# A change to a kernel

A Trainium2 kernel in Tile. Each change is traced through the code before it is run; then its result is given, and at the end why.

## The inputs

From the reference program:

~~~python
D_MODEL = 2048
BATCH = 1
SEQ = 256
DEPTH = 1
N_HEADS = 16
HEAD_DIM = D_MODEL // N_HEADS
N_KV_GROUPS = 4
GROUP_SIZE = N_HEADS // N_KV_GROUPS
Q_DIM = N_HEADS * HEAD_DIM
KV_DIM = N_KV_GROUPS * HEAD_DIM
CMP_LEN = 32
CMP_STRIDE = 16
SEL_BLOCK = 64
SEL_TOPN = 16
WINDOW = 512
Q_BLOCK = 64
SSM_CH = D_MODEL
SSM_GROUP = 16
SSM_NGROUPS = SSM_CH // SSM_GROUP
SSM_STATE = 64
DT_MIN = 1e-3
DT_MAX = 1e-1
D_FF = 4 * D_MODEL
EPS = 1e-6
NEG = -1e30
BIG = 1e6
PROJ_WIDTHS = [Q_DIM, KV_DIM, KV_DIM, KV_DIM, KV_DIM, KV_DIM, KV_DIM,
               3 * N_HEADS, SSM_CH, 2 * D_MODEL]
PROJ_COLS = sum(PROJ_WIDTHS)
PROJ_SPLITS = [int(v) for v in np.cumsum(PROJ_WIDTHS)[:-1]]
kernel_name = "hybrid_nsa_s5_gated_block"
~~~

The reference program's inputs, by name, type and shape:

~~~text
x: float32 [1, 256, 2048]
c: float32 [1, 2048]
w_ada: float32 [1, 2048, 12288]
b_ada: float32 [1, 12288]
g_mix: float32 [1, 2048]
w_in: float32 [1, 2048, 11312]
w_ck1: float32 [1, 32, 128, 128]
w_ck2: float32 [1, 128, 128]
pe_ck: float32 [1, 32, 128]
w_cv1: float32 [1, 32, 128, 128]
w_cv2: float32 [1, 128, 128]
pe_cv: float32 [1, 32, 128]
a_re: float32 [1, 128, 64]
a_im: float32 [1, 128, 64]
log_dt: float32 [1, 128]
b_re: float32 [1, 128, 64, 16]
b_im: float32 [1, 128, 64, 16]
c_re: float32 [1, 128, 16, 64]
c_im: float32 [1, 128, 16, 64]
d_skip: float32 [1, 2048]
w_glu: float32 [1, 2048, 2048]
b_glu: float32 [1, 2048]
w_out: float32 [1, 2048, 2048]
g_mlp: float32 [1, 2048]
w_up: float32 [1, 2048, 8192]
w_down: float32 [1, 8192, 2048]
g_final: float32 [2048]
~~~

## The kernel

This version passes the check below. Parts that the changes do not touch are left out, as marked.

~~~python
from contextlib import ExitStack
import numpy as np
import concourse.bass as bass
import concourse.tile as tile
from concourse import mybir
from concourse._compat import with_exitstack
FT = mybir.dt.float32
FR = mybir.dt.float32r
I32 = mybir.dt.int32
AF = mybir.ActivationFunctionType
OP = mybir.AluOpType
AX = mybir.AxisListType
D = 2048
SEQ = 256
NH = 16
HD = 128
EPS = 1e-6
MAGIC = 12582912.0
C_Q, C_KC, C_KS, C_VS, C_KW, C_VW, C_GT, C_SSM, C_GA, C_GB = (
    0, 2048, 3072, 3584, 4096, 4608, 5120, 5168, 7216, 9264)
A_SH1, A_SC1, A_GT1, A_SH2, A_SC2, A_GT2 = (i * D for i in range(6))
RAW, HI, LO = 4, 3, 3
SPLIT = 2
ADA2 = [0, 16, 16, 16, 32, 16]
ADA_PE = (0, 1, 3, 4, 5)
SCAN_END = 0.4
ATTN_WAIT = 5
AS0, AS1 = 2, 13
FIN_GAP = 2
LD0, LD1, P10, P11, P1N, IDLE = 8, 12, 12, 8, 69, 3
J_P1, J_P1C = 1, 0
J_PROJ, J_GLU, J_OUT, J_UP, J_DOWN = 1, 1, (1, 2), 1, (1, 2)
UP_WAIT = 6
U2_AHEAD = 2
ST = 3
CM0, CM1 = 3, 12
EM0, EM1, U0, U1, KI = 1, 7, 9, 11, 12
STK = 0
XL, XO = 1, 0
YL = 3
NORM = 1
TB0, TB1 = 4, 20
CY = (1, 2, 1)
LD2, PB, P1A = 52, 40, 38
CL0, CL1 = -30, -5
W_GB, W_GLU, W_OUT = (2, 16), (6, 10), (8, 0)
SQD = 2
YS = 6
VA, VB, VC = 2, 8, 10
KX = 20
IDLE2 = 2
KY = 0
CHUNKS = [(0, 2), (2, 4), (4, 8), (8, 12), (12, 16)]
LEAD, TAIL = 1, 3
PASS = (2, 3, 0, 1)
def constants():
    m = np.zeros((128, 464), np.float32)
    m[:, 0:128] = np.eye(128, dtype=np.float32)
    causal = np.where(np.arange(128)[None, :] <= np.arange(128)[:, None], 0.0, -1e30)
    end = np.arange(16) * 16 + 31
    ok0 = (end[None, :] <= np.arange(128)[:, None]) & (np.arange(16) < 15)[None, :]
    ok1 = (end[None, :] <= 128 + np.arange(128)[:, None]) & (np.arange(16) < 15)[None, :]
    m[:, 128:144] = np.where(ok0, 0.0, -1e30)
    m[:, 144:272] = causal
    m[:, 272:400] = causal
    m[:, 400:416] = np.where(ok1, 0.0, -1e30)
    m[:, 416:432] = ok0
    m[:, 432:448] = ok1
    m[0::32, 448] = 1.0
    m[:, 449] = 1.0
    return m
@with_exitstack
def block_kernel(ctx, tc, cst_in, x, c, w_ada, b_ada, g_mix, w_in, w_ck1, w_ck2, pe_ck,
                 w_cv1, w_cv2, pe_cv, a_re, a_im, log_dt, b_re, b_im, c_re, c_im, d_skip,
                 w_glu, b_glu, w_out, g_mlp, w_up, w_down, g_final, out):
    nc = tc.nc
    V, A, PE = nc.vector, nc.scalar, nc.tensor
    cp = ctx.enter_context(tc.tile_pool(name="const", bufs=1))
    rp = ctx.enter_context(tc.tile_pool(name="regions", bufs=1))
    wp = ctx.enter_context(tc.tile_pool(name="weights", bufs=1))
    sp = ctx.enter_context(tc.tile_pool(name="staging", bufs=1))
    pp_ = ctx.enter_context(tc.tile_pool(name="psum", bufs=1, space=bass.MemoryType.PSUM))
    dp = ctx.enter_context(tc.tile_pool(name="scratch", bufs=1, space=bass.MemoryType.DRAM))
    def bank(tag):
        return pp_.tile([128, 512], FT, tag=tag, name=tag)
    def pair_bank():
        return pp_.tile([128, 2, 512], FT, tag="T12", name="T12")
    def stage():
        return sp.tile([128, 512], FT, tag="st", name="st", bufs=ST)
    def big4():
        return sp.tile([128, 1024], FT, tag="s4", name="s4", bufs=2)
    def region(tag, n):
        return rp.tile([128, n], FT, tag=tag, name=tag)
    def scratch(name, shape):
        return dp.tile(shape, FT, tag=name, name=name)
    def fr(ap):
        return ap.bitcast(FR)
    def copy(out, in_, scale=1.0):
        A.activation(out=out, in_=in_, func=AF.Copy, scale=scale)
    def tt(out, a, b, op):
        V.tensor_tensor(out=out, in0=a, in1=b, op=op)
    def ts(out, a, s1, op1, s2=None, op2=None):
        if s2 is None:
            V.tensor_scalar(out=out, in0=a, scalar1=s1, scalar2=None, op0=op1)
        else:
            V.tensor_scalar(out=out, in0=a, scalar1=s1, scalar2=s2, op0=op1, op1=op2)
    def stt(out, a, s, b, op0, op1):
        V.scalar_tensor_tensor(out=out, in0=a, scalar=s, in1=b, op0=op0, op1=op1)
    def split(src, hi, lo):
        copy(hi, src)
        tt(lo, src, hi.bitcast(FT), OP.subtract)
    cst = cp.tile([128, 464], FT, name="cst")
    ident = cst[:, 0:128]
# ... lines 114 to 120 left out
    cols1 = cp.tile([128, 128], FT, name="cols1")
    cols2 = cp.tile([128, 64], FT, name="cols2")
    gmix_c, bada_c = cols1[:, 16:32], cols1[:, 32:128]
    gmlp_c, bglu_c, dskip_c, gfin_c = (cols2[:, 16 * i:16 * i + 16] for i in range(4))
    cond = cp.tile([128, 16], FT, name="cond")
    s1 = cp.tile([128, 16], FT, name="s1")
    sh1 = cp.tile([128, 16], FT, name="sh1")
    ada2 = cp.tile([128, 64], FT, name="ada2")
    gt1_c, sh2_c, sc2_c, gt2_c = (ada2[:, 16 * i:16 * i + 16] for i in range(4))
    s2 = cp.tile([128, 16], FT, name="s2")
    hb = cp.tile([128, 16], FT, name="hb")
    rbc = cp.tile([128, 256], FT, name="rbc")
    lam = cp.tile([128, 2, 64], FT, name="lam")
    l2r = cp.tile([128, 64], FT, name="l2r")
    l2i = cp.tile([128, 2, 64], FT, name="l2i")
    gates = cp.tile([128, 2, 48], FT, name="gates")
    small = cp.tile([128, 8], FT, name="small")
    ru = region("RU", 8192)
    uh = fr(ru[:, 0:4096]).rearrange("p (k t) -> p k t", k=16)
    ul = fr(ru[:, 4096:8192]).rearrange("p (k t) -> p k t", k=16)
    rx = region("RX", 16384)
    xT = rx[:, 0:4096].rearrange("p (k t) -> p k t", k=16)
    part = [rx[:, 4096 + 2048 * g:6144 + 2048 * g] for g in range(4)]
    tmp = rx[:, 12288:16384]
    rb = [region("RB0", 4096), region("RB1", 4096)]
    rs = region("RS", 4096)
    d_xT = scratch("d_xT", [128, 16, 256])
    d_kc = scratch("d_kc", [128, 64])
# ... lines 149 to 157 left out
    now = [0]
    def defer(n, fn):
        later.setdefault(now[0] + n, []).append(fn)
    def raw_tile():
        return wp.tile([128, 1024], FT, tag="raw", name="raw", bufs=RAW)
    def hi_tile():
        return wp.tile([128, 1024], FR, tag="hi", name="hi", bufs=HI)
    def lo_tile():
        return wp.tile([128, 1024], FR, tag="lo", name="lo", bufs=LO)
    class Unit:
        joint = lo_first = False
        def __init__(self, srcs, run, gemm=True, xprep=None, width=1024):
            self.srcs, self.do, self.gemm, self.xprep, self.width = srcs, run, gemm, xprep, width
        def load(self):
            self.raw = raw_tile()
            for view, src in self.srcs:
                nc.sync.dma_start(out=view(self.raw), in_=src)
        def prep(self):
            if self.gemm:
                w = self.width
                self.hi = hi_tile()[:, :w]
                copy(self.hi, self.raw[:, :w])
        def prep_lo(self):
            if self.gemm:
                w = self.width
                self.lo = lo_tile()[:, :w]
                tt(self.lo, self.raw[:, :w], self.hi.bitcast(FT), OP.subtract)
            if self.xprep:
                self.xs = self.xprep()
    def run_units(bgs):
# ... lines 188 to 193 left out
        def run_next():
            u = ready.pop(0)
            u.do(u)
        for i, u in enumerate(units):
# ... lines 198 to 204 left out
            if u.gemm:
                ready.append(u)
                while len(ready) > SPLIT or any(r.joint for r in ready[:-1]):
                    run_next()
            else:
# ... lines 210 to 216 left out
            for b in bgs:
                if b["start"] <= i:
                    if b.get("tick"):
                        span, at = b["end"] - b["start"] + 1, i - b["start"] + 1
                    else:
                        b.setdefault("from", count - 1)
                        span, at = max(1, gemms[min(b["end"], n - 1)] - b["from"]), count - b["from"]
                    want = min(b["total"], -(-b["total"] * at // span))
                    while b["done"] < want:
# ... lines 226 to 233 left out
        for i in sorted(later):
            for fn in later.pop(i):
                fn()
    def gemm_pass(src, col0, kts, ncol, k_first, k_last, xs, banks, finish, xprep=None, halves=None,
                  joint=1):
        per = 1024 // ncol
        nb = ncol // 256
        made, held = {}, []
        out_units = []
        def src_of(kt0):
            if halves is None:
                if per == 1:
                    return [(lambda r: r, src[kt0 * 128:(kt0 + 1) * 128, col0:col0 + ncol])]
                v = src[kt0 * 128:(kt0 + per) * 128, col0:col0 + ncol].rearrange("(k p) n -> p k n", p=128)
                return [(lambda r: r.rearrange("p (k n) -> p k n", k=per), v)]
            return [((lambda r, j=j: r[:, 512 * j:512 * j + 512]),
                     src[kt0 * 128:(kt0 + 1) * 128, h:h + 512]) for j, h in enumerate(halves)]
        def run(u, kt0):
            if kt0 == kts[0]:
                made["b"] = [bank(t) for t in banks]
            held.append((u, kt0))
            end = kt0 + per - 1 == kts[-1]
            if not end and len(kts) // per - kts.index(kt0) // per <= joint:
                return
            for j in range(ncol // 128):
                o = made["b"][j // 2][:, (j % 2) * 256:(j % 2) * 256 + 256]
                for w, k0 in held:
                    for t in range(per):
                        kt = k0 + t
                        xh, xl = w.xs if w.xprep else (xs[0][:, kt, :], xs[1][:, kt, :])
                        at = slice(t * ncol + j * 128, t * ncol + j * 128 + 128)
                        first, last = kt == kts[0], kt == kts[-1]
                        PE.matmul(out=o, lhsT=w.hi[:, at], rhs=xh, start=first and j % 2 == 0, stop=False,
                                  skip_group_check=True)
                        PE.matmul(out=o, lhsT=w.hi[:, at], rhs=xl, start=False, stop=False, skip_group_check=True)
                        PE.matmul(out=o, lhsT=w.lo[:, at], rhs=xh, start=False, stop=last, skip_group_check=True)
                if end and j % 2 == 1:
                    finish(j // 2, made["b"][j // 2])
            held.clear()
        for kt0 in kts[::per]:
            units_kt = Unit(src_of(kt0), lambda u, k=kt0: run(u, k),
                            xprep=(lambda k=kt0: xprep(k)) if xprep else None)
            units_kt.joint = joint > 1 and kt0 + per - 1 == kts[-1]
            out_units.append(units_kt)
        return out_units
    BA = ["A0", "A1", "A2", "A3"]
    chunks = CHUNKS
    def four_k(off, t0, n=256):
        return [(lambda r: r.rearrange("p (k n) -> p k n", k=4),
                 w_ada[0, t0 * 128:(t0 + 4) * 128, off:off + n].rearrange("(k p) n -> p k n", p=128))]
    def matvec4(ps, raw, t0):
        r = raw.rearrange("p (k n) -> p k n", k=4)
        for t in range(4):
            q = 32 * t
            PE.matmul(out=ps[q:q + 32, :], lhsT=cond[:, t0 + t:t0 + t + 1].to_broadcast([128, 32]),
                      rhs=r[:, t, :], start=t0 == 0, stop=t0 == 12, tile_position=(0, q), skip_group_check=True)
    def ada1_units(ci):
        k0, k1 = chunks[ci]
        w = (k1 - k0) * 128
        res = []
        for vi, off in enumerate((A_SC1, A_SH1)):
            hold = {}
            for c0 in range(0, w, 256):
                for t0 in range(0, 16, 4):
                    def run(u, t0=t0, c0=c0, vi=vi, hold=hold):
                        if t0 == 0 and c0 == 0:
                            hold["ps"] = bank("T0" if vi == 0 else "T3")
                        matvec4(hold["ps"][:, c0:c0 + 256], u.raw, t0)
                        if t0 == 12 and c0 + 256 == w:
                            st = stage()
                            copy(st[:, :w], hold["ps"][:, :w])
                            defer(1, lambda: ada1_cols(ci, vi, st))
                    res.append(Unit(four_k(off + k0 * 128 + c0, t0), run, gemm=False))
        return res
    def ada1_cols(ci, vi, st):
        k0, k1 = chunks[ci]
        n = k1 - k0
        ps = bank("T0" if vi == 0 else "T3")
        for j in range(n):
            PE.matmul(out=ps[:, j:j + 1], lhsT=st[:, j * 128:j * 128 + 128], rhs=sel, start=True, stop=True)
        if vi == 0:
            tt(s1[:, k0:k1], ps[:, :n], bada_c[:, 16 + k0:16 + k1], OP.add)
            stt(s1[:, k0:k1], s1[:, k0:k1], 1.0, gmix_c[:, k0:k1], OP.add, OP.mult)
        else:
            tt(sh1[:, k0:k1], ps[:, :n], bada_c[:, k0:k1], OP.add)
            for k in range(k0, k1, 2):
                defer(NORM * (k - k0) // 2, lambda k=k: norm_to(xT, s1, sh1, uh, ul, (k, k + 1)))
    def norm_to(src, s, sh, hi, lo, kts, row=rbc):
        t = {}
        for kt in kts:
            if (kt - kts[0]) % 2 == 0:
                st = stage()
                t[kt], t[kt + 1] = st[:, 0:256], st[:, 256:512]
            stt(t[kt], src[:, kt, :], s[:, kt:kt + 1], row, OP.mult, OP.mult)
            A.activation(out=hi[:, kt, :], in_=t[kt], func=AF.Identity, bias=sh[:, kt:kt + 1], scale=1.0)
        for kt in kts:
            stt(lo[:, kt, :], t[kt], sh[:, kt:kt + 1], hi[:, kt, :].bitcast(FT), OP.add, OP.subtract)
    un = {}
    def first_pass_units(ci):
        k0, k1 = chunks[ci]
        res = []
        for g in PASS:
            def finish(b, ps, g=g):
                acc = part[g][:, b * 512:(b + 1) * 512]
                if ci == 0:
                    copy(acc, ps)
                elif ci < len(chunks) - 1 or g < 3:
                    tt(acc, ps, acc, OP.add)
                else:
                    st = stage()
                    tt(st, ps, acc, OP.add)
                    A.dma_start(out=d_k[:, 2 * b:2 * b + 2, :], in_=st.rearrange("p (k t) -> p k t", k=2))
            kw = dict(halves=(C_KS, C_KW)) if g == 3 else {}
            col0 = (C_SSM, C_SSM + 1024, C_KC, 0)[g]
            res += gemm_pass(w_in[0], col0, list(range(k0, k1)), 1024, True, True, (uh, ul), BA, finish, joint=J_P1 if ci >= J_P1C else 1, **kw)
        return res
    def merge(a, b, lead=LEAD, tail=TAIL):
        res = a[:lead]
        a = a[lead:]
        ia = 0
        for ib, u in enumerate(b):
            res.append(u)
            want = min(len(a), (ib + 1) * len(a) // (len(b) - tail))
            res += a[ia:want]
            ia = want
        return res
    xt_done = {}
    def prelude():
        r1 = stage()[:, 0:128]
        nc.sync.dma_start(out=r1[0:16], in_=c.rearrange("o (k p) -> (o k) p", p=128))
        A.dma_start(out=r1[16:32], in_=g_mix.rearrange("o (k p) -> (o k) p", p=128))
        nc.sync.dma_start(out=r1[32:128], in_=b_ada.rearrange("o (k p) -> (o k) p", p=128))
        A.dma_start(out=cst, in_=cst_in)
        xs = rs.rearrange("p (t d) -> p t d", t=2)
        for t in range(2):
            nc.sync.dma_start(out=xs[:, t, :], in_=x[0, t * 128:(t + 1) * 128, :])
        r2 = stage()[:, 0:128]
        for i, a in enumerate((g_mlp, b_glu, d_skip)):
            nc.gpsimd.dma_start(out=r2[16 * i:16 * i + 16], in_=a.rearrange("o (k p) -> (o k) p", p=128))
        nc.gpsimd.dma_start(out=r2[48:64], in_=g_final.rearrange("(k p) -> k p", p=128))
        ps = bank("A0")
        PE.transpose(ps[:, 0:128], r1, ident)
        V.tensor_copy(out=cols1, in_=ps[:, 0:128])
        A.activation(out=cond, in_=cols1[:, 0:16], func=AF.Silu)
        return xs, r2
    def x_chain(xs, r2):
        tmp_sq = tmp[:, 0:2048]
        for t in range(2):
            for k in range(0, 16, 4):
                ps = bank(BA[(k // 4) % 4])
                for j in range(4):
                    PE.transpose(ps[:, j * 128:j * 128 + 128], xs[:, t, (k + j) * 128:(k + j + 1) * 128], ident)
                V.tensor_copy(out=xT[:, k:k + 4, t * 128:t * 128 + 128], in_=ps.rearrange("p (k t) -> p k t", k=4))
                if k == 4:
                    A.activation(out=tmp_sq, in_=xs[:, t, :], func=AF.Square, accum_out=small[:, t:t + 1])
                    yield
            yield
        ts(small[:, 0:2], small[:, 0:2], 1.0 / D, OP.mult, EPS, OP.add)
        rstd(small[:, 2:4], small[:, 0:2], small[:, 4:6])
        yield
        rms_row(bank("A0"))
        ps = bank("A1")
        PE.transpose(ps[:, 0:64], r2[0:64, :], ident[0:64, 0:64])
        V.tensor_copy(out=cols2, in_=ps[:, 0:64])
        ts(hb, bglu_c, 0.5, OP.mult)
        yield
    def keep_x():
        nc.gpsimd.dma_start(out=d_xT, in_=xT)
        yield
    def rstd(o, ssum, t):
        A.activation(out=t, in_=ssum, func=AF.Sqrt)
        V.reciprocal(out=o, in_=t)
        stt(t, o, -0.5, o, OP.mult, OP.mult)
        tt(t, t, ssum, OP.mult)
        stt(o, t, 1.5, o, OP.add, OP.mult)
    def v_exp(o, src, s):
        k, r, p, k1, k2 = s[:5]
        ts(r, src, -104.0, OP.max, 89.0, OP.min)
        ts(k, r, 1.44269504088896341, OP.mult, MAGIC, OP.add)
        ts(k, k, MAGIC, OP.subtract)
        stt(r, k, -0.693359375, r, OP.mult, OP.add)
        yield
        stt(r, k, 2.12194440e-4, r, OP.mult, OP.add)
        ts(p, r, 1.9875691500e-4, OP.mult, 1.3981999507e-3, OP.add)
        for cf in (8.3334519073e-3, 4.1665795894e-2, 1.6666665459e-1, 5.0000001201e-1):
# ... lines 419 to 441 left out
    def s5_loads():
        nc.sync.dma_start(out=ldt, in_=log_dt[0].rearrange("(q g) -> q g", g=2))
        nc.sync.dma_start(out=are, in_=a_re[0].rearrange("(q g) p -> q (g p)", g=2))
        nc.sync.dma_start(out=aim, in_=a_im[0].rearrange("(q g) p -> q (g p)", g=2))
        yield
    def s5_loads2():
        for i, a in enumerate((c_re, c_im)):
            nc.sync.dma_start(out=rcw[:, i], in_=a[0])
            yield
        for i, a in enumerate((b_re, b_im)):
            nc.sync.dma_start(out=rbw[:, i, :], in_=a[0].rearrange("(q g) p c -> q (g p c)", g=2))
            yield
    def s5_prep():
# ... lines 455 to 466 left out
        ts(n, n, MAGIC, OP.subtract)
        stt(r, n, -1.5703125, ait, OP.mult, OP.add)
        stt(r, n, -4.837512969970703125e-4, r, OP.mult, OP.add)
        yield
        stt(r, n, -7.54978995489188216e-8, r, OP.mult, OP.add)
        tt(r2, r, r, OP.mult)
        ts(s, r2, -1.9515295891e-4, OP.mult, 8.3321608736e-3, OP.add)
# ... lines 474 to 485 left out
        tt(co, co, r2, OP.mult)
        stt(co, r2, -0.5, co, OP.mult, OP.add)
        ts(co, co, 1.0, OP.add)
        yield
        ts(q, n, 0.25, OP.mult, -0.375, OP.add)
        ts(q, q, MAGIC, OP.add)
        ts(q, q, MAGIC, OP.subtract)
        stt(n, q, -4.0, n, OP.mult, OP.add)
        yield
        sg_s, sg_c, od, ev = (sc[:, 18 + i] for i in range(4))
# ... lines 496 to 546 left out
    def wait(n):
        for _ in range(n):
            yield
    def s5_operands():
# ... lines 551 to 556 left out
        def half():
            turn[0] += 1
            return pb[:, turn[0] % 2, :]
        ps = half()
# ... lines 561 to 563 left out
        coef = cp.tile([128, 2, 64], FT, tag="t1", name="coef")
# ... lines 565 to 599 left out
        def cmul(o, z, w):
            wr, wi = (w[:, i, :].unsqueeze(2).to_broadcast([128, 64, 16]) for i in range(2))
            for i, op in enumerate((OP.subtract, OP.add)):
                tt(o[i], z[i], wr, OP.mult)
                yield from wait(CY[0])
                tt(t4, z[1 - i], wi, OP.mult)
                yield from wait(CY[1])
                tt(o[i], o[i], t4, op)
                yield from wait(CY[2])
# ... lines 609 to 619 left out
        un["k0"] = cp.tile([128, 512], FT, tag="k0", name="k0")
# ... lines 621 to 671 left out
    def s5_keep():
        for i in range(4):
            nc.sync.dma_start(out=d_c[:, 2 + i // 2, 1024 * (i % 2):1024 * (i % 2) + 1024],
                                in_=tmp[:, 1024 * i:1024 * i + 1024])
            yield
    def s5_channels():
        un["r"] = region("RS", 4096)
        un["u"] = un["r"].rearrange("p (k a c) -> p k a c", k=16, a=2)
        for k in range(16):
            copy(un["u"][:, k], rx[:, 4096 + 256 * k:4352 + 256 * k].rearrange("p (c a) -> p a c", a=2))
            if k % 4 == 3:
                yield
# ... lines 684 to 686 left out
        def load(c4):
            stk = big4().rearrange("p (k w c) -> p k w c", k=4, w=2)
            for w in range(2):
                for h in range(2):
                    for a in range(2):
                        (nc.gpsimd if STK == 0 else nc.sync if STK == 1 else A).dma_start(out=stk[64 * h + 32 * a:64 * h + 32 * a + 32, :, w, :],
                                            in_=u[64 * w + 32 * h:64 * w + 32 * h + 32, 4 * c4:4 * c4 + 4, a, :])
            return stk
        un["stk"] = [load(0), load(1)]
        yield
        def go():
            yield from e_steps(un["stk"], load, u, bl)
        un["E"] = go()
    def e_steps(stks, load, u, bl):
        un["X"] = region("RX", 16384)
        X = un["X"].rearrange("p (c r q) -> p c r q", r=2, q=64)
# ... lines 703 to 725 left out
    def s5_scan():
        X = un["Xv"]
        t1 = cp.tile([128, 2, 64], FT, name="t1", tag="t1", bufs=1)
        t2 = cp.tile([128, 2, 64], FT, name="t2", tag="t2", bufs=1)
        lr = l2r.unsqueeze(1).to_broadcast([128, 2, 64])
        for k in range(1, 128):
            p = X[:, k - 1]
            tt(t1, p, lr, OP.mult)
            tt(t2, p[:, ::-1, :], l2i, OP.mult)
            tt(t1, t1, X[:, k], OP.add)
            tt(X[:, k], t1, t2, OP.add)
            yield
    def s5_matrices(i):
        r = region(f"RB{i}", 4096)
        un.setdefault("c", {})[i] = r.rearrange("p (r q n) -> p r q n", r=2, q=64)
        for n in range(0, 4096, 1024):
            nc.sync.dma_start(out=r[:, n:n + 1024],
                              in_=d_c[:, 2 * i + n // 2048, n % 2048:n % 2048 + 1024])
            yield
    def s5_outputs():
        cm = un["c"]
        X, u, k0 = un["Xv"], un["u"], un["k0"]
        turned = {}
        def turn(ct):
            t = sp.tile([128, 1024], FT, tag="xs", name="xs", bufs=2).rearrange("p (r q c) -> p r q c", r=2, q=4)
            for r_ in range(2):
                copy(t[:, r_], X[:, :, r_, 4 * ct:4 * ct + 4].rearrange("p c q -> p q c"))
            turned[ct] = t
        for ct in range(16):
# ... lines 755 to 783 left out
    def vs_units():
        made = {}
        def run(u, kt):
            if kt == 0:
                made["b"] = [bank(t) for t in BA]
            lo = u.lo
            for t in range(2):
                xh, xl = uh[:, kt, t * 128:t * 128 + 128], ul[:, kt, t * 128:t * 128 + 128]
                for s in range(2):
                    o = made["b"][2 * t + s]
                    at = slice(512 * s, 512 * s + 512)
                    PE.matmul(out=o, lhsT=xh, rhs=u.hi[:, at], start=kt == 0, stop=False)
                    PE.matmul(out=o, lhsT=xl, rhs=u.hi[:, at], start=False, stop=False)
                    PE.matmul(out=o, lhsT=xh, rhs=lo[:, at], start=False, stop=kt == 15)
                    if kt == 15:
                        st = stage()
                        copy(st, o)
                        A.dma_start(out=d_v[:, t, s, :], in_=st)
# ... lines 802 to 804 left out
    def gate_unit():
        def run(u):
            ps = bank("T0")
            h3 = u.hi.rearrange("p (k n) -> p k n", n=48)
            l3 = u.lo.rearrange("p (k n) -> p k n", n=48)
            for kt in range(16):
                o = ps[0:48, 0:256]
                PE.matmul(out=o, lhsT=h3[:, kt], rhs=uh[:, kt, :], start=kt == 0, stop=False)
                PE.matmul(out=o, lhsT=h3[:, kt], rhs=ul[:, kt, :], start=False, stop=False)
                PE.matmul(out=o, lhsT=l3[:, kt], rhs=uh[:, kt, :], start=False, stop=kt == 15)
            st = stage()
            A.activation(out=st[0:48, 0:256], in_=ps[0:48, 0:256], func=AF.Tanh, scale=0.5)
            def fin():
                p2 = bank("T0")
                for t in range(2):
                    PE.transpose(p2[:, 48 * t:48 * t + 48], st[0:48, t * 128:t * 128 + 128], ident[0:48, 0:48])
                ts(gates.rearrange("p i n -> p (i n)"), p2[:, 0:96], 0.5, OP.mult, 0.5, OP.add)
            defer(1, fin)
# ... lines 823 to 825 left out
    def wide_stage():
        if "r" not in spare:
            spare["r"] = region("RB1", 4096)
        spare["n"] += 1
        at = 512 * (spare["n"] % 8)
        return spare["r"][:, at:at + 512]
    def proj_units(col0, dst, kt0, func, scale, wide):
        res = []
        for g in range(2):
            def finish(b, ps, g=g):
                st = wide_stage() if wide else stage()
                A.activation(out=st, in_=ps, func=func, scale=scale)
                k = kt0 + g * 8 + 2 * b
                A.dma_start(out=dst[:, k:k + 2, :], in_=st.rearrange("p (k t) -> p k t", k=2))
            res += gemm_pass(w_in[0], col0 + 1024 * g, list(range(16)), 1024, True, True, (uh, ul), BA, finish, joint=J_PROJ)
        return res
    def ada2_units(vec, half, tag):
        off = (A_GT1, A_SH2, A_SC2, A_GT2)[vec] + 1024 * half
        hold = {}
        def run(u, kt):
            if kt == 0:
                hold["a"] = big4()
                ts(hold["a"], u.raw, cond[:, 0:1], OP.mult)
            else:
                stt(hold["a"], u.raw, cond[:, kt:kt + 1], hold["a"], OP.mult, OP.add)
            if kt == 15:
                defer(FIN_GAP, fin1)
        def fin1():
            ps = bank(tag)
            for i in range(2):
                PE.matmul(out=ps[32 * i:32 * i + 32, :], lhsT=ones32, rhs=hold["a"][:, 512 * i:512 * i + 512],
                          start=True, stop=True, tile_position=(0, 32 * i))
            hold["s"] = stage()
            copy(hold["s"][0:64], ps[0:64, :])
            defer(FIN_GAP, fin2)
        def fin2():
            ps = bank(tag)
            for j in range(4):
                PE.transpose(ps[:, 64 * j:64 * j + 64], hold["s"][0:64, 128 * j:128 * j + 128], ident[0:64, 0:64])
            k0 = 16 * vec + 8 * half
            bk = 32 + 16 * vec + 8 * half
            tt(ada2[:, k0:k0 + 8].rearrange("p (h j) -> p h j", h=2),
               ps[:, 0:256].rearrange("p (j h n) -> p h j n", j=4, h=2)[:, :, :, 0],
               bada_c[:, bk:bk + 8].rearrange("p (h j) -> p h j", h=2), OP.add)
            if vec == 2 and half == 1:
                stt(s2, sc2_c, 1.0, gmlp_c, OP.add, OP.mult)
        return [Unit([(lambda r: r, w_ada[0, kt * 128:(kt + 1) * 128, off:off + 1024])],
                     lambda u, k=kt: run(u, k), gemm=False) for kt in range(16)]
    def ada2_pe_units(vec, quarter):
        off = (A_GT1, A_SH2, A_SC2, A_GT2)[vec] + 512 * quarter
        hold = {}
        def run(u, j, half):
            hold[half] = u.raw
            if half == 0:
                return
            if j == 0:
                hold["s"] = big4()[:, 0:512]
            ps = bank("T3")
            for kt in range(16):
                r = hold[kt // 8].rearrange("p (k n) -> p k n", k=8)
                q = 32 * (kt % 4)
                PE.matmul(out=ps[q:q + 32, 0:128], lhsT=cond[:, kt:kt + 1].to_broadcast([128, 32]),
                          rhs=r[:, kt % 8, :], start=kt < 4, stop=kt >= 12, tile_position=(0, q))
            copy(hold["s"][:, 128 * j:128 * j + 128], ps[:, 0:128])
            if j == 3:
                defer(1, fin)
        def fin():
            ps = bank("T3")
            for j in range(4):
                PE.transpose(ps[:, 128 * j:128 * j + 128], hold["s"][:, 128 * j:128 * j + 128], ident)
            k0 = 16 * vec + 4 * quarter
            V.tensor_reduce(out=ada2[:, k0:k0 + 4], in_=ps.rearrange("p (j g n) -> p j g n", j=4, g=4)[:, :, :, 0],
                            axis=AX.X, op=OP.add)
            tt(ada2[:, k0:k0 + 4], ada2[:, k0:k0 + 4], bada_c[:, 32 + k0:36 + k0], OP.add)
            if vec == 2 and quarter == 3:
                stt(s2, sc2_c, 1.0, gmlp_c, OP.add, OP.mult)
# ... lines 902 to 905 left out
    at = {}
    def attn_setup():
# ... lines 908 to 917 left out
        vc = cp.tile([128, 512], FT, tag="k0", name="vc")
# ... lines 919 to 932 left out
    def load_tb():
        for g in range(4):
            hs_ = slice(4 * g, 4 * g + 4)
            nc.sync.dma_start(out=at["tB"][:, hs_, :], in_=d_g[:, 16 + 4 * g:20 + 4 * g, :])
            yield
# ... lines 938 to 947 left out
        ps = bank("T0")
# ... lines 949 to 964 left out
    def compress_units():
        hold = {}
        res = []
        for l0 in range(0, 32, 8):
            for s, w in enumerate((w_ck1, w_cv1)):
                def run(u, l0=l0, s=s):
                    hold[s] = u
                    if s == 0:
                        return
                    if l0 == 0:
                        hold["ps"] = bank("T0")
                    ps = hold["ps"]
                    for l in range(l0, l0 + 8):
                        for i in range(2):
                            wl = hold[i].raw.rearrange("p (l e) -> p l e", l=8)[:, l - l0, :]
                            v, o = l // 16, l % 16
                            xs_ = cz["t"][:, i, v, o].rearrange("p g n -> p (g n)")
                            PE.matmul(out=ps[64 * i:64 * i + 60, 0:128], lhsT=xs_, rhs=wl, start=l == 0, stop=l == 31,
                                      tile_position=(0, 64 * i), skip_group_check=True)
                    if l0 == 24:
                        fin1()
                res.append(Unit([(lambda r: r.rearrange("p (l e) -> p l e", l=8),
                                  w[0, l0:l0 + 8].rearrange("l d e -> d l e"))], run, gemm=False))
        def fin1():
            hid = czr[:, 512:640]
            V.memset(hid, 0.0)
            for i in range(2):
                A.activation(out=hid[64 * i:64 * i + 60, :], in_=hold["ps"][64 * i:64 * i + 60, 0:128],
                             func=AF.Gelu_apprx_tanh)
            hv = czr[:, 768:896].rearrange("p (g n) -> p g n", g=4)
            V.memset(czr[:, 640:960], 0.0)
            defer(1, lambda: fin2(hid, hv))
        def fin2(hid, hv):
            ht = czr[:, 640:768]
            kc = czr[:, 896:960].rearrange("p (g n) -> p g n", g=4)
            ps = bank("T0")
            PE.transpose(ps[:, 0:128], hid, ident)
            V.tensor_copy(out=ht[:, 0:60], in_=ps[:, 0:60])
            V.tensor_copy(out=hv[:, :, 0:15], in_=ps[:, 64:124].rearrange("p (g n) -> p g n", g=4))
            defer(1, lambda: fin3(ht, hv, kc))
        def fin3(ht, hv, kc):
            ps = bank("T0")
            PE.matmul(out=ps[:, 0:60], lhsT=cz["w2"][:, 0:128], rhs=ht[:, 0:60], start=True, stop=True)
            V.tensor_copy(out=kc[:, :, 0:15], in_=ps[:, 0:60].rearrange("p (g n) -> p g n", g=4))
            nc.gpsimd.dma_start(out=d_kc, in_=czr[:, 896:960])
            ps = bank("T3")
            for g in range(4):
                PE.matmul(out=ps[0:32, 128 * g:128 * g + 128], lhsT=hv[:, g, :], rhs=cz["w2"][:, 128:256],
                          start=g == 0, stop=True, skip_group_check=True)
            vc = czr[0:32, 960:1472]
            copy(vc, ps[0:32, :])
            A.dma_start(out=d_vc, in_=vc)
        return res
    def attention():
        fa = at["free"]
        P = [fa[:, 832 * i:832 * i + 832] for i in range(2)]
        PT = [fa[:, 1664:2688]] * 2
# ... lines 1022 to 1025 left out
        S = {}
        def scores(h):
            g = h // 4
            S0, S1 = bank("T0"), pair_bank()
            PE.matmul(out=S0[:, 0:272], lhsT=q[:, h, 0:128], rhs=K[:, g, 0:272], start=True, stop=True)
            PE.matmul(out=S1[:, 0, 0:272], lhsT=q[:, h, 128:256], rhs=K[:, g, 0:272], start=True, stop=True)
            PE.matmul(out=S1[:, 1, 16:272], lhsT=q[:, h, 128:256], rhs=K[:, g, 272:528], start=True, stop=True)
            S["s"] = S0, S1
        def exps(h):
# ... lines 1035 to 1038 left out
            tt(S0[:, 0:272], S0[:, 0:272], m0, OP.add)
            V.tensor_reduce(out=mx[:, 0:1], in_=S0[:, 0:16], axis=AX.X, op=OP.max)
            V.tensor_reduce(out=mx[:, 1:3], in_=S0[:, 16:272].rearrange("p (s n) -> p s n", s=2), axis=AX.X, op=OP.max)
            tt(S1[:, 0, 0:16], S1[:, 0, 0:16], m1c, OP.add)
            ts(nm[:, 0:3], mx[:, 0:3], -1.0, OP.mult)
            tt(S1[:, 1, 16:272], S1[:, 1, 16:272], m0[:, 16:272], OP.add)
            V.tensor_reduce(out=mx[:, 3:4], in_=S1[:, 0, 0:16], axis=AX.X, op=OP.max)
            V.tensor_reduce(out=mx[:, 4:6], in_=S1[:, :, 16:272].rearrange("p b (s n) -> p s b n", s=2), axis=AX.XY, op=OP.max)
            ts(nm[:, 3:6], mx[:, 3:6], -1.0, OP.mult)
            A.activation(out=pc[:, 0, 0:16], in_=S0[:, 0:16], func=AF.Exp, bias=nm[:, 0:1])
            for s in range(2):
                A.activation(out=p[:, 128 * s:128 * s + 128], in_=S0[:, 16 + 128 * s:144 + 128 * s], func=AF.Exp,
                             bias=nm[:, 1 + s:2 + s], accum_out=su[:, 1 + s:2 + s])
            A.activation(out=pc[:, 1, 0:16], in_=S1[:, 0, 0:16], func=AF.Exp, bias=nm[:, 3:4])
            for s in range(2):
                A.activation(out=p[:, 256 + 256 * s:512 + 256 * s].rearrange("p (b n) -> p b n", b=2),
                             in_=S1[:, :, 16 + 128 * s:144 + 128 * s], func=AF.Exp,
                             bias=nm[:, 4 + s:5 + s], accum_out=su[:, 4 + s:5 + s])
        def weigh(h):
# ... lines 1058 to 1061 left out
            V.tensor_reduce(out=su.rearrange("p (i b) -> p i b", i=2)[:, :, 0], in_=pc[:, :, 0:16], axis=AX.X, op=OP.add)
            ts(su, su, 1e-30, OP.max)
            V.reciprocal(out=cf, in_=su)
            tt(cf.rearrange("p (i b) -> p i b", i=2), cf.rearrange("p (i b) -> p i b", i=2),
# ... lines 1066 to 1068 left out
            for s in range(2):
                A.activation(out=p[:, 128 * s:128 * s + 128], in_=p[:, 128 * s:128 * s + 128], func=AF.Copy,
                             scale=cf[:, 1 + s:2 + s])
                ts(p[:, 256 + 256 * s:512 + 256 * s], p[:, 256 + 256 * s:512 + 256 * s], cf[:, 4 + s:5 + s], OP.mult)
        def turn1(h):
            p, o = P[h % 2], PT[h % 2]
            ps = bank("T3")
            for s in range(2):
                PE.transpose(ps[:, 256 * s:256 * s + 128], p[:, 128 * s:128 * s + 128], ident)
                PE.transpose(ps[:, 256 * s + 128:256 * s + 256], p[:, 256 + 256 * s:384 + 256 * s], ident)
            copy(o[:, 0:512], ps)
        def turn2(h):
            p, o = P[h % 2], PT[h % 2]
            ps = bank("A2")
            for s in range(2):
                PE.transpose(ps[:, 128 * s:128 * s + 128], p[:, 384 + 256 * s:512 + 256 * s], ident)
            for i in range(2):
                PE.transpose(ps[0:32, 256 + 128 * i:384 + 128 * i], p[:, 768 + 32 * i:800 + 32 * i], ident)
            copy(o[:, 512:768], ps[:, 0:256])
            copy(o[0:32, 768:1024], ps[0:32, 256:512])
        def values(h):
            g = h // 4
            o = PT[h % 2]
            ps = bank("A3")
            hd = slice(128 * g, 128 * g + 128)
            PE.matmul(out=ps[:, 0:256], lhsT=vv[:, 0, 0, hd], rhs=o[:, 0:256], start=True, stop=False, skip_group_check=True)
            PE.matmul(out=ps[:, 0:256], lhsT=vv[:, 0, 1, hd], rhs=o[:, 256:512], start=False, stop=False, skip_group_check=True)
            PE.matmul(out=ps[:, 0:256], lhsT=at["vc"][0:32, g, :], rhs=o[0:32, 768:1024], start=False, stop=False, skip_group_check=True)
            PE.matmul(out=ps[:, 128:256], lhsT=vv[:, 1, 0, hd], rhs=o[:, 512:640], start=False, stop=False, skip_group_check=True)
            PE.matmul(out=ps[:, 128:256], lhsT=vv[:, 1, 1, hd], rhs=o[:, 640:768], start=False, stop=True, skip_group_check=True)
            stt(m[:, h, :], at["tA"][:, h, :], 1.0, ps[:, 0:256], OP.add, OP.mult)
        for h in range(NH + 1):
            if h < NH:
# ... lines 1102 to 1113 left out
    def glu_units():
        res = []
        ry = {}
        def xs_of(kt0):
            if "h" not in ry:
                ry["h"], ry["l"] = uh, ul
                ry["n"] = 0
            while ry["n"] < min(16, kt0 + 2):
                k = ry["n"]
                split(un["ys"][:, k, :], ry["h"][:, k, :], ry["l"][:, k, :])
                ry["n"] += 1
        un["split"] = xs_of
        class View:
            def __init__(self, key):
                self.key = key
            def __getitem__(self, i):
                xs_of(i[1] + YL)
                return ry[self.key][i]
        for g in range(4):
            def finish(b, ps, g=g):
                st = stage()
                ct = g * 4 + 2 * b
                for j in range(2):
                    A.activation(out=st[:, 256 * j:256 * j + 256], in_=ps[:, 256 * j:256 * j + 256], func=AF.Tanh,
                                 scale=0.5, bias=hb[:, ct + j:ct + j + 1])
                ys = un["ys"][:, ct:ct + 2, :].rearrange("p k t -> p (k t)")
                tb = at["tB"][:, ct:ct + 2, :].rearrange("p k t -> p (k t)")
                stt(st, st, 1.0, ys, OP.add, OP.mult)
                stt(tb, tb, 1.0, st, OP.add, OP.mult)
            us = gemm_pass(w_glu[0], 512 * g, list(range(16)), 512, True, True, (View("h"), View("l")), BA[:2], finish,
                           joint=J_GLU)
            res += us
        return res
    hs = {}
    def out_units():
        def slot(i):
            if "s" not in hs:
                hs["s"] = region("RB0", 4096)
            f = hs["s"]
            return fr(f[:, 512 * i:512 * i + 256]), fr(f[:, 512 * i + 256:512 * i + 512])
        res = []
        for g in range(2):
            made = {}
            def xprep(kt, g=g, made=made):
                for k in range(kt, min(16, kt + 1 + XO)):
                    if k not in made:
                        made[k] = hi, lo = slot(k % 8)
                        m2 = at["m"][:, k, :]
                        if g == 0:
                            stt(m2, at["tB"][:, k, :], 0.5, m2, OP.mult, OP.add)
                        copy(hi, m2, scale=0.5)
                        stt(lo, m2, 0.5, hi.bitcast(FT), OP.mult, OP.subtract)
                return made[kt]
            def finish(b, ps, g=g):
                if "h" not in hs:
                    hs["r"] = region("RS", 4096)
                    hs["h"] = hs["r"].rearrange("p (k t) -> p k t", k=16)
                acc = at["free"][:, 0:512]
                ct = g * 8 + 2 * b
                for j in range(2):
                    stt(hs["h"][:, ct + j, :], ps[:, 256 * j:256 * j + 256], gt1_c[:, ct + j:ct + j + 1],
                        at["q"][:, ct + j, :], OP.mult, OP.add)
                hv = hs["h"][:, ct:ct + 2, :].rearrange("p k t -> p (k t)")
                if g == 0:
                    defer(1, lambda: sumsq(hv, acc, ct == 0))
                else:
                    squares(b, hv, acc, at["free"][:, 512 + 512 * b:1024 + 512 * b])
                    if b == 3:
                        row = rms_row(sums["ps"][:, 1])
                        u2_start(row)
            res += gemm_pass(w_out[0], 1024 * g, list(range(16)), 1024, True, True, None, BA, finish, xprep=xprep,
                             joint=J_OUT[g])
        def first(old=res[0].prep):
            nc.gpsimd.dma_start(out=at["q"], in_=d_xT)
            old()
            defer(4, sqrt_table)
        res[0].prep = first
        return res
    def sqrt_table():
        A.activation(out=small[:, 6:7], in_=one, func=AF.Sqrt)
    sums = {}
    def sumsq(h, acc, first):
        if first:
            A.activation(out=acc, in_=h, func=AF.Square)
        else:
            st = stage()
            A.activation(out=st, in_=h, func=AF.Square)
            defer(1, lambda: tt(acc, acc, st, OP.add))
    def squares(b, h, acc, sq, turn=None):
        A.activation(out=sq, in_=h, func=AF.Square)
        if b == 0:
            sums["ps"], sums["sq"] = pair_bank(), []
        ps = sums["ps"][:, 0]
        def add(t, first=False, last=False):
            for j in range(2):
                for k in range(2):
                    PE.matmul(out=ps[:, k:k + 1], lhsT=t[:, 256 * j + 128 * k:256 * j + 128 * k + 128], rhs=one,
                              start=first and j == 0 and k == 0, stop=last and j == 1, skip_group_check=True)
        if b and b <= SQD:
            tt(acc, acc, sums["sq"][b - 1], OP.add)
        if turn:
            turn()
        if b == 3:
            add(acc, first=True)
            for t in sums["sq"][SQD:]:
                add(t)
            add(sq, last=True)
            sv = small[:, 0:2]
            ts(sv, ps[:, 0:2], 1.0 / D, OP.mult, EPS, OP.add)
            rstd(small[:, 2:4], sv, small[:, 4:6])
        sums["sq"].append(sq)
    def rms_row(ps):
        for t in range(2):
            PE.matmul(out=ps[:, t * 128:t * 128 + 128], lhsT=small[:, 2 + t:3 + t].to_broadcast([128, 128]),
                      rhs=ident, start=t == 0, stop=True, skip_group_check=True)
        copy(rbc, ps[:, 0:256])
        return ps[:, 0:256]
    u2 = {}
    def u2_start(row):
        r = region("RU", 8192)
        u2["h"] = fr(r[:, 0:4096]).rearrange("p (k t) -> p k t", k=16)
        u2["l"] = fr(r[:, 4096:8192]).rearrange("p (k t) -> p k t", k=16)
        for kt in range(0, 16, 2):
            if kt < 2:
                u2_tile(kt, row)
            else:
                defer(kt - U2_AHEAD, lambda kt=kt: u2_tile(kt, rbc))
    def u2_tile(kt, row):
        norm_to(hs["h"], s2, sh2_c, u2["h"], u2["l"], (kt, kt + 1), row)
    h1 = {}
    class U2View:
        def __init__(self, key):
            self.key = key
        def __getitem__(self, i):
            return u2[self.key][i]
    def up_units():
        res = []
        for g in range(8):
            def finish(b, ps, g=g):
                if "h" not in h1:
                    h1["h"] = region("RX", 16384).rearrange("p (k t) -> p k t", k=64)
                ct = g * 8 + 2 * b
                o = h1["h"][:, ct:ct + 2, :].rearrange("p k t -> p (k t)")
                A.activation(out=o, in_=ps, func=AF.Relu)
                defer(1, lambda: A.activation(out=o, in_=o, func=AF.Square))
            res += gemm_pass(w_up[0], 1024 * g, list(range(16)), 1024, True, True, (U2View("h"), U2View("l")), BA, finish, joint=J_UP)
        return res
    fin = {}
    def down_units():
        def slot(i):
            if "r" not in fin:
                fin["r"] = region("RB0", 4096)
            f = fin["r"]
            return fr(f[:, 512 * i:512 * i + 256]), fr(f[:, 512 * i + 256:512 * i + 512])
        res = []
        for g in range(2):
            made = {}
            def xprep(kt, made=made):
                for k in range(kt, min(64, kt + 1 + XL)):
                    if k not in made:
                        made[k] = slot(k % 8)
                        split(h1["h"][:, k, :], *made[k])
                return made[kt]
            def finish(b, ps, g=g):
                if "o" not in fin:
                    fin["u"] = region("RU", 8192)
                    fin["o"] = fin["u"][:, 0:4096].rearrange("p (t n) -> p t n", t=2)
                    fin["acc"] = fin["u"][:, 4096:4608]
                    fin["sq"] = fin["u"][:, 4608:6656]
                    fin["t"] = region("RB1", 4096)
                ct = g * 8 + 2 * b
                h = hs["h"][:, ct:ct + 2, :]
                for j in range(2):
                    stt(h[:, j, :], ps[:, 256 * j:256 * j + 256], gt2_c[:, ct + j:ct + j + 1], h[:, j, :],
                        OP.mult, OP.add)
                hv = h.rearrange("p k t -> p (k t)")
                acc = fin["acc"]
                t = fin["t"][:, 512 * b:512 * b + 512]
                for j in range(2):
                    if g == 0 or j == 0:
                        A.activation(out=t[:, 256 * j:256 * j + 256], in_=h[:, j, :], func=AF.Copy,
                                     scale=gfin_c[:, ct + j:ct + j + 1])
                    else:
                        ts(t[:, 256 * j:256 * j + 256], h[:, j, :], gfin_c[:, ct + j:ct + j + 1], OP.mult)
                def turn():
                    pb = bank(("T0", "T3")[b % 2])
                    for tok in range(2):
                        for j in range(2):
                            PE.transpose(pb[:, tok * 256 + j * 128:tok * 256 + j * 128 + 128],
                                         t[:, 256 * j + 128 * tok:256 * j + 128 * tok + 128], ident)
                    o = fin["o"][:, :, ct * 128:ct * 128 + 256]
                    copy(o, pb.rearrange("p (t n) -> p t n", t=2))
                if g == 0:
                    defer(1, lambda: sumsq(hv, acc, ct == 0))
                    defer(1 + b, turn)
                else:
                    squares(b, hv, acc, fin["sq"][:, 512 * b:512 * b + 512], fin.pop("turn", None))
                    fin["turn"] = turn
                    if b == 3:
                        turn()
                        last()
            res += gemm_pass(w_down[0], 1024 * g, list(range(64)), 1024, True, True, None, BA, finish, xprep=xprep,
                             joint=J_DOWN[g])
        return res
    def last():
        o = fin["o"]
        for q in range(4):
            for t in range(2):
                v = o[:, t, 512 * q:512 * q + 512]
                if t == 0:
                    ts(v, v, small[:, 2 + t:3 + t], OP.mult)
                else:
                    A.activation(out=v, in_=v, func=AF.Copy, scale=small[:, 2 + t:3 + t])
                (nc.sync if t == 0 else nc.scalar).dma_start(
                    out=out[0, t * 128:t * 128 + 128, 512 * q:512 * q + 512], in_=v)
    def weave(main, extra, tail=6, head=0):
        if not extra:
            return list(main)
        res, ie = [], 0
        for i, u in enumerate(main):
            res.append(u)
            want = max(0, min(len(extra), (i + 1 - head) * len(extra) // (len(main) - tail - head)))
            res += extra[ie:want]
            ie = want
        return res
    with tc.manual_schedule():
# ... lines 1340 to 1354 left out
        def some(a=[next(dist)]):
            lo_, a[0] = a[0], next(dist)
            return e2[lo_:a[0]]
# ... lines 1358 to 1362 left out
        marks["gb"] = len(units)
        units += weave(proj_units(C_GB, d_g, 16, AF.Tanh, 0.5, False), some(), *W_GB)
        marks["glu"] = len(units)
        units += weave(glu_units(), some(), *W_GLU)
# ... lines 1367 to 1375 left out
        def at_(name, f, nxt):
            return int(marks[name] + f * (marks[nxt] - marks[name]))
# ... lines 1378 to 1399 left out
_INS = ["x", "c", "w_ada", "b_ada", "g_mix", "w_in", "w_ck1", "w_ck2", "pe_ck", "w_cv1", "w_cv2", "pe_cv",
        "a_re", "a_im", "log_dt", "b_re", "b_im", "c_re", "c_im", "d_skip", "w_glu", "b_glu", "w_out",
        "g_mlp", "w_up", "w_down", "g_final"]
def kernel(**inputs):
    import concourse.bacc as _bacc
    import concourse.tile as _tile
    from concourse import mybir as _mybir
    from concourse.bass_utils import run_bass_kernel_spmd as _run
    nc = _bacc.Bacc("TRN2", target_bir_lowering=False, num_devices=1, dynamic_dma_scratch_size=8192)
    arrays = {"in_cst_dram": constants()}
    for name in _INS:
        arrays[f"in_{name}_dram"] = np.ascontiguousarray(inputs[name])
    args = [nc.dram_tensor(n, a.shape, _mybir.dt.from_np(a.dtype), kind="ExternalInput").ap()
            for n, a in arrays.items()]
    o = nc.dram_tensor("out_0_dram", (1, SEQ, D), FT, kind="ExternalOutput").ap()
# ... lines 1415 to 1419 left out
~~~

## The check

Each version is built for the chip and then run in the instruction-level simulator with its race detector on. The run must end, and the outputs must be finite and agree with the reference within bounds. A version can fail by a data race, a semaphore race, a deadlock, NaN or inf, wrong values, a read of memory that it has not written, or a refusal by the build. The simulator fills memory that was never written with NaN and refuses most reads of bytes that still belong to an earlier tile. Tile gives a tile its slot at its first write; tiles of one tag take their slots in the order in which the code first writes them, while other ready work may be reordered; a deadlock over slots is found when the kernel is built.

## Change 1, to the kernel above

~~~diff
--- before.py
+++ after.py
@@ -29,9 +29,8 @@
 FIN_GAP = 2
 LD0, LD1, P10, P11, P1N, IDLE = 8, 12, 12, 8, 69, 3
 J_P1, J_P1C = 1, 0
-J_PROJ, J_GLU, J_OUT, J_UP, J_DOWN = 1, 1, (1, 2), 1, (1, 2)
+J_PROJ, J_GLU, J_OUT, J_DOWN = 1, 1, (1, 2), (1, 2)
 UP_WAIT = 6
-U2_AHEAD = 2
 ST = 3
 CM0, CM1 = 3, 12
 EM0, EM1, U0, U1, KI = 1, 7, 9, 11, 12
@@ -276,6 +275,25 @@
             units_kt.joint = joint > 1 and kt0 + per - 1 == kts[-1]
             out_units.append(units_kt)
         return out_units
+    def wide_pass(src, col0, pairs, finish):
+        made, res = {}, []
+        def run(u, k0):
+            if k0 == 0:
+                made["b"] = [bank(t) for t in BA]
+            for j in range(4):
+                o = made["b"][j]
+                for t in range(2):
+                    xp = pairs(k0 + t)
+                    at = slice(512 * t + 128 * j, 512 * t + 128 * j + 128)
+                    PE.matmul(out=o, lhsT=u.hi[:, at], rhs=xp, start=k0 + t == 0, stop=False, skip_group_check=True)
+                    PE.matmul(out=o[:, 0:256], lhsT=u.lo[:, at], rhs=xp[:, 0], start=False, stop=k0 + t == 15,
+                              skip_group_check=True)
+                if k0 == 14:
+                    finish(j, o)
+        for k0 in range(0, 16, 2):
+            v = src[k0 * 128:(k0 + 2) * 128, col0:col0 + 512].rearrange("(k p) n -> p k n", p=128)
+            res.append(Unit([(lambda r: r.rearrange("p (k n) -> p k n", k=2), v)], lambda u, k=k0: run(u, k)))
+        return res
     BA = ["A0", "A1", "A2", "A3"]
     chunks = CHUNKS
     def four_k(off, t0, n=256):
@@ -1230,33 +1248,36 @@
         return ps[:, 0:256]
     u2 = {}
     def u2_start(row):
-        r = region("RU", 8192)
+        u2["r"] = r = region("RU", 8192)
         u2["h"] = fr(r[:, 0:4096]).rearrange("p (k t) -> p k t", k=16)
         u2["l"] = fr(r[:, 4096:8192]).rearrange("p (k t) -> p k t", k=16)
         for kt in range(0, 16, 2):
             if kt < 2:
                 u2_tile(kt, row)
             else:
-                defer(kt - U2_AHEAD, lambda kt=kt: u2_tile(kt, rbc))
+                defer(kt // 2 - 1, lambda kt=kt: u2_tile(kt, rbc))
     def u2_tile(kt, row):
         norm_to(hs["h"], s2, sh2_c, u2["h"], u2["l"], (kt, kt + 1), row)
     h1 = {}
-    class U2View:
-        def __init__(self, key):
-            self.key = key
-        def __getitem__(self, i):
-            return u2[self.key][i]
     def up_units():
         res = []
-        for g in range(8):
+        def pairs(kt):
+            return fr(u2["r"]).rearrange("p (s k t) -> p k s t", s=2, k=16)[:, kt]
+        for g in range(16):
             def finish(b, ps, g=g):
                 if "h" not in h1:
                     h1["h"] = region("RX", 16384).rearrange("p (k t) -> p k t", k=64)
-                ct = g * 8 + 2 * b
-                o = h1["h"][:, ct:ct + 2, :].rearrange("p k t -> p (k t)")
-                A.activation(out=o, in_=ps, func=AF.Relu)
-                defer(1, lambda: A.activation(out=o, in_=o, func=AF.Square))
-            res += gemm_pass(w_up[0], 1024 * g, list(range(16)), 1024, True, True, (U2View("h"), U2View("l")), BA, finish, joint=J_UP)
+                if b % 2 == 0:
+                    h1["st"] = stage()
+                st = h1["st"][:, 256 * (b % 2):256 * (b % 2) + 256]
+                copy(st, ps[:, 256:512])
+                tt(st, ps[:, 0:256], st, OP.add)
+                if b % 2:
+                    st = h1["st"]
+                    ct = g * 4 + b - 1
+                    o = h1["h"][:, ct:ct + 2, :].rearrange("p k t -> p (k t)")
+                    defer(1, lambda: stt(o, st, 0.0, st, OP.max, OP.mult))
+            res += wide_pass(w_up[0], 512 * g, pairs, finish)
         return res
     fin = {}
     def down_units():
~~~

### Trace

1. Hunks in order.
- Constants: `J_UP` and `U2_AHEAD` are deleted; the other names remain.
- `wide_pass`: new. Each unit holds two 128-row k tiles of 512 columns in one `raw`/`hi`/`lo` set and writes four banks A0..A3, one per output tile, 512 columns each.
- `u2_start`: keeps the RU tile as `u2["r"]`; deferral goes from `kt - 2` to `kt // 2 - 1`.
- `U2View` is deleted; `pairs(kt)` views RU as hi and lo together.
- `up_units`: 16 groups of 512 columns. `finish` adds the bank halves through a `st` tile (tag "st", three slots), then a deferred `stt` writes h1 (RX).

2. Deleted names. The printed readers of `J_UP`, `U2_AHEAD` and `U2View` were the old up pass and `u2_start`, all rewritten. Unit count: old 8 × 16 = 128, new 16 × 8 = 128, so positions derived from the length of the list do not shift. The scheduling lines near the end and part of `run_units` are left out and are not guessed at.

3. Weight load. `src[k0*128:(k0+2)*128, col0:col0+512]` becomes [128, 2, 512], and `r.rearrange("p (k n) -> p k n", k=2)` of [128,1024] has the same shape. It is the form `gemm_pass` builds with `per` 2 for `w_glu`. Columns for g=15 are 7680..8191, the last of 8192. Rows for k0=14 are 1792..2047. `at = 512*t + 128*j` picks k tile t and output tile j; the maximum is 512+384+128 = 1024, inside.

4. The moving operand. RU is 8192 = 2 × 16 × 256; "p (s k t) -> p k s t" then `[:, kt]` gives [128, 2, 256] with steps 4096 and 1. s=0 starts at 256·kt, which is `u2["h"][:, kt]`; s=1 starts at 4096+256·kt, which is `u2["l"][:, kt]`. Largest element: 4096 + 15·256 + 255 = 8191. Both were written through float32r views, and `fr(...)` reads float32r, so the type agrees with `u.hi`. Does the later step leave the partition? No, 4096 elements stay in a row of 8192, and the step is below the 32768 that the Trainium skill's SBUF page names as failing the 16-bit field. `fr` receives a whole tile rather than a slice; other tiles take AP methods such as `rearrange` and `unsqueeze` directly, but a printed `bitcast` on a whole tile is not available, so a small build doubt remains.

5. Is the output shape legal? `o` is [128,512], the moving count is 2·256 = 512, one bank of 2 KiB. The skill's tensor engine page gives a moving maximum of 128×512 for all dtypes, and `vs_units` already moves 512 float32r columns into a bank. The 2-D output against a 3-D operand has equal element counts; whether the builder compares ranks is not shown. This is another residual risk, not a finding.

6. Accumulation, bank j. Unit k0=0, t=0: `start=True` over 512 columns clears the bank's bits and overwrites all 512: hi·xh in 0:256, hi·xl in 256:512. Then `u.lo` with `xp[:, 0]`, `start=False`, adds lo·xh on columns 0:256, whose bits are set. t=1 adds to both. A middle unit, k0=6, covers k tiles 6 and 7, all without start. At k0=14, t=1, `k0+t == 15` sets stop on 0:256. Each bank sees exactly one start, and no two j share a bank. Sum of halves: hi·xh + lo·xh + hi·xl, the same three products as before.

7. Columns 256:512 never receive `stop=True`. Does the read fail? The stop bit has no effect on hardware per the PSUM page, and `skip_group_check=True` is given. In `values`, columns 0:128 likewise receive only `stop=False` before `stt` reads `ps[:, 0:256]`, so the kernel's checker already meets that state. Closed.

8. `finish` arithmetic. Bank b holds output tile g·4+b. b=0 takes a stage and fills 0:256; b=1 fills 256:512 with ct = 4g. b=2 takes another; b=3 has ct = 4g+2. For g=15, b=3: ct=62, tiles 62 and 63, the last of 64. `stt(o, st, 0.0, st, OP.max, OP.mult)` is max(x,0)·x, equal to relu squared. Do closures mix tiles? `st` and `o` are locals of each call, and `st = h1["st"]` is assigned before the lambda is made, so the two deferred calls keep their own tiles. Closed.

9. Operands and PSUM conflicts. `copy` reads ps 256:512 on ACT and writes SBUF; `tt` reads ps 0:256 plus SBUF `st`, so only one PSUM input. Could ACT and DVE hit the bank together? `tt` reads the `st` that `copy` wrote, so its wait follows the copy's completion. PE meanwhile works on bank j+1. The next group's `bank(t)` tiles take the one slot only after the previous tile's readers, both already issued. Closed.

10. Are u2 tiles written before the up matmuls? `u2_start` runs in the last out unit, which is joint (`J_OUT[1]` is 2). With adjacent gemm units, appending up unit 0 at index T makes `any(r.joint ...)` true, so the last out unit runs at T. Queue then: up0. At T+1 it holds two; at T+2 three exceed SPLIT and up0 runs. Unit m runs at T+2+m and reads k tiles 2m, 2m+1. `u2_tile(2m)` fires at T+m-1, for m=1 at T, for m=7 at T+6 against unit 7 at T+9. The margin is three trips. Extra units before up do not shorten it. Deferral 0 existed before (2-2), and `norm_to` writes both kt and kt+1 in hi and lo. Closed as far as printed lines go.

11. Stage slots. A group end holds two `st` tiles until the next trip; three slots exist. Last `u2_tile` is at T+6, the first group end at T+9, so normalising stages are gone. An `ada2_units` stage could hold the third slot over FIN_GAP; two plus one still fit. The next group end is eight units later. No tile waits for a later-issued reader. Closed.

12. Later readers. RX's first write is now the deferred DVE `stt`; its old tiles were last read in earlier stages. Down prepares k=0,1 first, written long before; k=60..63 come from the last group, deferred one trip, while down needs them about sixty units on. RU is reallocated in down's first `finish`, after all up matmuls were issued. `hs["h"]` is unchanged.

13. Weighing. No fault was followed to a failure. The riskiest new access is the paired read of RU by `pairs`, closed by `u2_tile` writing `(kt, kt + 1)` three trips earlier and by the view's 4096 step matching `r[:, 4096:8192]`. Remaining doubt is a builder refusal of the 3-D moving operand or the bitcast on a whole tile. The forecast is that the version passes.

Verdict before the run: it passes the check (chance of passing: 84 in 100).

### Result

The version passed the check. It also gave the right result on a Trainium2 chip.

## Why change 1 passed

A near version read memory that it had not written, or went out of bounds:

~~~text
RuntimeError: Attempt to read data for sbuf tensor RU_12100 (id: 1042) accessed memory that's potentially conflicting with
  - RU_87 (line 93, id: 21)
~~~

From that version to this one:

~~~diff
--- before.py
+++ after.py
@@ -30,7 +30,6 @@
 LD0, LD1, P10, P11, P1N, IDLE = 8, 12, 12, 8, 69, 3
 J_P1, J_P1C = 1, 0
-J_PROJ, J_GLU, J_OUT, J_UP, J_DOWN = 1, 1, (1, 2), 1, (1, 2)
+J_PROJ, J_GLU, J_OUT, J_DOWN = 1, 1, (1, 2), (1, 2)
 UP_WAIT = 6
-U2_AHEAD = 2
 ST = 3
 CM0, CM1 = 3, 12
@@ -1257,5 +1256,5 @@
                 u2_tile(kt, row)
             else:
-                defer(kt - U2_AHEAD, lambda kt=kt: u2_tile(kt, rbc))
+                defer(kt // 2 - 1, lambda kt=kt: u2_tile(kt, rbc))
     def u2_tile(kt, row):
         norm_to(hs["h"], s2, sh2_c, u2["h"], u2["l"], (kt, kt + 1), row)
~~~

The easiest break is the pace of the RU writes. Each `wide_pass` unit reads two k tiles, `pairs(k0 + t)` for t in 0, 1, so unit m needs tiles 2m and 2m+1. If the last out unit runs at trip T and the first up units follow with no other unit between them (the lines that place them are left out), unit m runs at T+2+m. `defer(kt // 2 - 1, ...)` writes tiles 2m, 2m+1 at T+m-1, three trips ahead up to m=7 (T+6 against T+9).

The near version kept `defer(kt - U2_AHEAD, ...)` with `U2_AHEAD = 2`, one pair every two trips. That gives T+2m-2: for m=4, T+6 against T+6; for m=5, T+8 against T+7. On that count unit 5 at the latest reads k tile 10 before `u2_tile` has written it; whether unit 4 already does depends on order within a trip, which is in left-out lines of `run_units`.

The message fits: a read through the new RU tile, `RU_12100`, met bytes still belonging to `RU_87`, likely the first RU holding `uh` and `ul`. It names no instruction. The rule, a tile's bytes must be written under that tile before most reads of them, comes from the check and the message.

The trace in hindsight. Step 10 decided it: it set the firing trip of each `u2_tile` against the unit that reads it, and its T+6 against T+9 for unit 7 recounts. Step 10 rests partly on left-out lines of `run_units`, step 11 on the unseen placing of the ada2 units, step 12 on unseen last reads of the old RX tiles. The result settles the builder doubts of steps 4 and 5: the whole-tile `fr(u2["r"])` and the 3-D moving operand against a 2-D `o` are accepted. Step 7's missing stop on columns 256:512 is settled too, on the chip as well.

To carry over. When a unit's work is regrouped so that it consumes more tiles of an operand per trip, recompute every deferred write of that operand against the reading trip, for the middle and last units as well as the first.
